# A change to a kernel

A Trainium2 kernel in raw Bass. Each change is traced through the code before it is run; then its result is given, and at the end why.

## The inputs

From the reference program:

~~~python
D_MODEL = 1024
BATCH = 1
SEQ = 512
DEPTH = 1
CHUNK = 64
A_HEADS = D_MODEL // 128
A_HEAD_DIM = 64
A_LEFT_CHUNKS = 8
A_BAND = A_LEFT_CHUNKS + 1
A_MAX_REL = 128
B_HEADS = D_MODEL // 128
B_Q_LORA = D_MODEL // 4
B_KV_LORA = D_MODEL // 8
B_NOPE = 64
B_ROPE = 32
B_V_DIM = 64
B_QK_DIM = B_NOPE + B_ROPE
ROPE_THETA = 10000.0
Q_BLOCK = 128
A_WIDTH = A_HEADS * A_HEAD_DIM
B_WIDTH = B_HEADS * B_V_DIM
D_MIX = A_WIDTH + B_WIDTH
IN_COLS = 3 * A_WIDTH + B_Q_LORA + B_KV_LORA + B_ROPE
D_FF = ((8 * D_MODEL // 3 + 127) // 128) * 128
EPS = 1e-6
NEG_INF = -1e30
CONV_WIDTH = D_MODEL // 2
RWKV_WIDTH = D_MODEL - CONV_WIDTH
RWKV_HEAD = 64
RWKV_HEADS = RWKV_WIDTH // RWKV_HEAD
CONV_K = 31
DECAY_LORA = 64
A_LORA = 64
GATE_LORA = 160
D_FF_2 = 2816
FFN_CONV_K = 3
N_RWKV_IN = 3 * RWKV_WIDTH + DECAY_LORA + A_LORA + GATE_LORA
N_IN = 2 * CONV_WIDTH + N_RWKV_IN
RMS_EPS = 1e-6
LN_EPS = 1e-5
LNX_EPS = 64e-5
_drawn_inputs = setup_inputs
def setup_inputs(seed=0):
    out = dict(first_inputs(seed))
    for name, value in second_inputs(seed + 1).items():
        if name != "x":
            out[name + "_2"] = value
    return out
def setup_inputs(seed=0):
    import zlib
    import numpy as np
    out = dict(_drawn_inputs(seed))
    spreads = {}
    factors = {'mix_norm': 4.59,
     'a_q_norm': 8.0,
     'a_k_norm': 8.0,
     'b_q_lat_norm': 8.0,
     'b_kv_lat_norm': 7.97,
     'b_q_nope_norm': 8.0,
     'b_q_rope_norm': 8.0,
     'b_k_nope_norm': 8.0,
     'b_k_rope_norm': 8.0,
     'ffn2_norm': 2.696,
     'mix_pre_g_2': 2.737,
     'mix_post_g_2': 3.769,
     'conv_dw_b_2': 7.093,
     'conv_ln_g_2': 15.96,
     'conv_ln_b_2': 37.096,
     'w2_2': 5.873,
     'k_k_2': 39.82,
     'k_a_2': 3.992,
     'lnx_g_2': 18.68,
     'lnx_b_2': 50.85,
     'ffn_pre_g_2': 2.869,
     'ffn_post_g_2': 4.144,
     'ffn_dw_b_2': 7.506}
    for name, (base, spread) in spreads.items():
        noise = np.random.default_rng([zlib.crc32(name.encode()), seed]).standard_normal(out[name].shape)
        drawn = base * np.exp(spread * noise) if base else spread * noise
        out[name] = __import__('jax').numpy.asarray(drawn.astype(out[name].dtype))
    for name, factor in factors.items():
        out[name] = (out[name] * factor).astype(out[name].dtype)
    return out
~~~

## The kernel

This version passes the check below. Parts that the changes do not touch are left out, as marked.

~~~python
from contextlib import ExitStack
import numpy as np
import concourse.bass as bass
from concourse import mybir
P = 128
T = 512
NT = T // P
D = 1024
KD = D // P
DFF = 2816
KF = DFF // P
CH = 64
NC = T // CH
RING = 4
SLAB = KD * P
DOWN_CUT = [(0, 8), (8, 16), (16, 22)]
CONV_K = 31
# ... lines 18 to 25 left out
SLABS = [("gu1", 2 * KF), ("down1", 24), ("in1", 16), ("uq", 2), ("ukv", 1), ("out1", 8),
         ("gu2", 2 * KF), ("down2", 24), ("in2", 23), ("out2", 8), ("up", 2 * KF), ("down3", 24)]
def starts(items):
    at, n = {}, 0
    for name, count in items:
        at[name] = n
        n += count
    return at, n
SLAB_AT, N_SLABS = starts(SLABS)
N_LOADS = -(-N_SLABS // RING) * RING
VEC_COLS = [("ffn1_norm", 8), ("mix_norm", 8), ("a_q_norm", 1), ("a_k_norm", 1), ("b_q_lat_norm", 2),
            ("b_kv_lat_norm", 1), ("b_q_nope_norm", 1), ("b_q_rope_norm", 1), ("b_k_nope_norm", 1),
            ("b_k_rope_norm", 1), ("ffn2_norm", 8), ("final_norm", 8), ("ada_b", 48),
# ... lines 39 to 43 left out
BOTH_COLS = [("ident", 128), ("head2", 2), ("ones", 1)]
BLOCK1_COLS = [("head4", 4), ("quarter", 1), ("swap", 128)]
BLOCK2_COLS = [("eye64", 64), ("su", 64), ("iu", 64), ("niu", 64), ("np0", 64), ("nq0", 64),
               ("off32", 64), ("off64", 64), ("center", 128), ("block", 128), ("mean512", 128), ("keep", 512)]
BOTH_AT, N_BOTH = starts(BOTH_COLS)
# ... lines 49 to 55 stand in the diff
RK_STEPS = ["tv", "tk tb tq", "ar+p0", "mr+mt", "q0", "q1 p1", "x", "p2+r1", "q2", "r2 q3", "r3", "rt1", "y1", "r4",
            "rt2", "y2", "r5", "w+z", "g+rho", "hd", "y", "d"]
def recurrence_plan():
    plan, made, unit = {}, 0, 0
    first = RK_STEPS.index("q0") + 1
    order = [(0, step) for step in RK_STEPS[:-1]] + [(1, step) for step in RK_STEPS[:first]] + [(0, RK_STEPS[-1])] + \
        [(1, step) for step in RK_STEPS[first:]]
    for half, step in order:
        for g in range(2):
            for item in step.split():
                parts = item.split("+")
# ... lines 67 to 102 left out
def build(nc, x_in, slabs, ada_in, vec_in, both_in, block1_in, block2_in, rope_in, relb_in, lora_in, g2b_in,
          y_out):
    ctx = ExitStack()
    with ctx:
# ... lines 107 to 127 left out
        mod_t, small_t = place("mod", 48 + 32), place("small", 256)
# ... lines 129 to 132 left out
        xT, h_hi, h_lo = tiles(xT_t, KD), tiles(hi_t, KD), tiles(lo_t, KD)
        w_raw, w_hi, w_lo = (tiles(t, RING, SLAB) for t in (wraw_t, whi_t, wlo_t))
        tmp = tiles(tmp_t, 6)
        act_hi, act_lo = tiles(acth_t, KF), tiles(actl_t, KF)
        def slot(name, at, n, dt=F32, w=T):
# ... lines 138 to 173 left out
        mid_a = slot("mid_a", 0, KD)
        mid_h = tiles(place("mid_h", KD * T, offset=h_at), KD)
        bank_pair = [ctx.enter_context(nc.psum_tensor(f"banks{i}", [P, 2 * T], F32)) for i in range(4)]
        bank = [bank_pair[i // 2][:, T * (i % 2):T * (i % 2) + T] for i in range(8)]
        def vec(k, j=0, n=1):
            return vec_t[:, VEC_AT[k] + j:VEC_AT[k] + j + n]
        def const(k):
            for t, at, cols in ((both_t, BOTH_AT, BOTH_COLS), (block1_t, BLOCK1_AT, BLOCK1_COLS),
                                (block2_t, BLOCK2_AT, BLOCK2_COLS)):
                if k in at:
                    return t[:, at[k]:at[k] + dict(cols)[k]]
# ... lines 185 to 189 left out
        n_std, n_rs = small_t[:, 0:4], small_t[:, 4:8]
        both_ms, both_std, both_rs2, both_rs = (small_t[:, 8 + 4 * i:12 + 4 * i] for i in range(4))
# ... lines 192 to 198 left out
        def S(name):
            if name not in sems:
                sems[name] = ctx.enter_context(nc.semaphore(name))
            return sems[name]
# ... lines 203 to 265 left out
        def _(sp):
            for dst, src in ((both_t, both_in), (vec_t, vec_in)):
                sp.dma_start(dst[:, :], src).then_inc(S("tables_in"), 16)
            for h in range(2):
                sp.dma_start(xT[:, 4 * h:4 * h + 4, :], x_in[:, 4 * h:4 * h + 4, :]).then_inc(S(f"x_in{h}"), 16)
                for r in (2 * h, 2 * h + 1):
                    sp.dma_start(w_raw[:, r, :], slabs[r]).then_inc(S(f"w_raw_in{r}"), 16)
            sp.dma_start(block1_t[:, :], block1_in).then_inc(S("block1_in"), 16)
            reordered, after = SLAB_AT["in2"] // RING, -(-SLAB_AT["out2"] // RING)
            with sp.Fori(1, reordered) as i:
                for r in range(RING):
                    sp.wait_ge(S("slab_done"), i * RING + (r + 1 - RING))
                    sp.dma_start(w_raw[:, r, :], slabs[i * RING + r]).then_inc(S(f"w_raw_in{r}"), 16)
            for n in range(reordered * RING, after * RING):
                sp.wait_ge(S("slab_done"), n + 1 - RING)
                sp.dma_start(w_raw[:, n % RING, :], slabs[slab_source(n)]).then_inc(S(f"w_raw_in{n % RING}"), 16)
            with sp.Fori(after, N_LOADS // RING) as i:
                for r in range(RING):
# ... lines 284 to 290 stand in the diff
        def _(pool):
            def split(n, r, loads):
                pool.wait_ge(S(f"w_raw_in{r}"), loads)
                pool.nop(nofuse=True)
                nc.gpsimd.tensor_scalar(w_hi[:, r, :], w_raw[:, r, :], 1.0, 1.0, ALU.mult, ALU.mult).then_inc(S("w_hi"), 1)
                pool.wait_ge(S("w_hi"), n + 1)
                nc.gpsimd.tensor_tensor(w_lo[:, r, :], w_raw[:, r, :], w_hi[:, r, :], ALU.subtract).then_inc(S("w_split"), 1)
            def normalise(t):
                _, _, L = pair_step(t)
                pool.wait_ge(S("row_recip"), t + 1)
# ... lines 301 to 308 stand in the diff
                    split(i * RING + r, r, i * 16 + 16)
            for n in range(before * RING, SLAB_AT["out1"] + 3):
                split(n, n % RING, 16 * (n // RING + 1))
            nc.gpsimd.memset(maskb[:, 0, :], 0.0).then_inc(S("mask_made"), 1)
            pool.wait_ge(S("mask_made"), 1)
            nc.gpsimd.memset(maskb[0:CH, 0, T - CH:T], -1e30).then_inc(S("mask_made"), 1)
            for t in range(8 * NT):
# ... lines 316 to 324 stand in the diff
            def passes(out, hi, lo, rhs_hi, rhs_lo, start, stop):
                mm(out, hi, rhs_hi, start=start, stop=False, skip_group_check=True)
                mm(out, hi, rhs_lo, start=False, stop=False, skip_group_check=True)
                return mm(out, lo, rhs_hi, start=False, stop=stop, skip_group_check=True)
            def product(out, n, r, act_h, act_l, ks=range(KD), first=0, start=True, stop=True, wait_k=None, at_slab=0):
                pe.wait_ge(S("w_split"), n + 1)
                for i, k in enumerate(ks):
                    if wait_k is not None:
                        wait_k(k)
                    w = slice(P * (at_slab + i), P * (at_slab + i) + P)
                    hi, lo = w_hi[:, r, w], w_lo[:, r, w]
                    a, b = start and i == 0, stop and i == len(ks) - 1
                    last = passes(out, hi, lo, act_h[:, first + k, :], act_l[:, first + k, :], a, b)
# ... lines 338 to 344 stand in the diff
                            wait_bank(n)
                            pe.wait_ge(S("w_split"), at + n + 1)
                        if n == 0:
                            wait_k(k)
                        w, r = slice(P * k, P * k + P), (at + n) % RING
# ... lines 350 to 357 stand in the diff
                mm(out, act_h[:, k, tok], w_lo[:, r, w], start=False, stop=False, skip_group_check=True)
                return mm(out, act_l[:, k, tok], w_hi[:, r, w], start=False, stop=stop, skip_group_check=True)
            def stat(out, square, mask, start, width):
                for t in range(NT):
                    last = mm(out[:, width * t:width * t + width], square[:, P * t:P * t + P], mask,
                              start=start and t == 0, stop=True, skip_group_check=True)
                return last
# ... lines 365 to 375 left out
            def norm_stats(name):
                if name == "ffnpre":
                    for j in range(KD):
                        pe.wait_ge(S("pre_square"), j + 1)
# ... lines 380 to 389 stand in the diff
                pe.wait_ge(S("gained_square"), 8)
                stat(bank[4], tmp[:, 3, :], const("ones"), False, 1).then_inc(S("gained_stat"), 1)
            def norm_spread(name):
                q = NORMS.index(name)
# ... lines 394 to 410 stand in the diff
            def down(name, o, done, done_at, norm):
                at = SLAB_AT[name]
                for m in range(KD):
                    if m >= 4:
                        pe.wait_ge(S(done), done_at + m - 3)
                    elif name == "down3":
# ... lines 417 to 424 left out
                if norm in LATE:
                    return
                norm_stats(norm)
                if norm == "mixpre":
                    gained_stats()
                    pe.wait_ge(S("both_rs"), 1)
                    spread(bank[6], both_rs, 1).then_inc(S("both_spread"), 1)
                    pe.wait_ge(S("norm_rs"), NORMS.index(norm) + 1)
                    spread(bank[5], n_rs, 1).then_inc(S("norm_spread"), 1)
                else:
                    norm_spread(norm)
            pe.wait_ge(S("tables_in"), 32)
# ... lines 437 to 459 left out
            for m in range(16):
                if m == 0:
                    first_two(at, after_norm("mix"), lambda n: pe.wait_ge(S("x_new"), 5 + n), "mix")
                elif 2 <= m < 12:
                    if m >= 4:
                        pe.wait_ge(S("in1_raw"), m - 3)
                    product(bank[m % 4], at + m, (at + m) % RING, h_hi, h_lo).then_inc(S("slab_done"), 1)
                elif m >= 12:
                    pe.wait_ge(S("w_split"), at + m + 1)
# ... lines 469 to 486 left out
            for t in range(14):
# ... lines 488 to 494 left out
                if t in (0, 3, 6):
                    pe.wait_ge(S("w_split"), n + 1)
# ... lines 497 to 611 left out
            def project(m):
                before = m - 4
# ... lines 614 to 621 left out
            def free_banks(name, g, half):
                _, b, _, parts = RK_PLAN[half, name, g]
                for bk in range(b, b + parts):
                    if bk in last_use:
                        before, value = last_use[bk]
# ... lines 627 to 709 left out
            def recurrence(half):
# ... lines 711 to 791 left out
                for c in range(1, NC - 1):
                    for g in range(2):
# ... lines 794 to 802 left out
                        src = mHD if c == 1 else mS
# ... lines 804 to 842 left out
            def conv_stats():
                for j in range(4):
                    pe.wait_ge(S("conv_square"), j + 1)
                    stat(bank[7], conv_square[j], const("ones"), j == 0, 1).then_inc(S("conv_stat"), 1)
            def conv_spread():
                pe.wait_ge(S("conv_rs"), 1)
                pe.wait_ge(S("conv_d"), 4)
                spread(bank[6], n_rs, 1).then_inc(S("conv_spread"), 1)
            first_two(at, after_norm("mixpre"), lambda n: pe.wait_ge(S("x_new"), 21 + n))
# ... lines 852 to 876 left out
            for m in range(4, KD):
                pe.wait_ge(S("mid_a"), m - 3)
                product(bank[m % 4], at + m, (at + m) % RING, h_hi, h_lo).then_inc(S("slab_done"), 1)
            norm_stats("mixpost")
            norm_spread("mixpost")
            norm_stats("ffnpre")
            norm_spread("ffnpre")
            at = SLAB_AT["up"]
            def up_pair(i, u):
                for m in range(2):
                    n = 2 * u + m
                    pe.wait_ge(S("taps"), i * 4 + (n + 1))
                    product(bank[n], i * 4 + (at + n), (at + n) % RING, h_hi, h_lo).then_inc(S("slab_done"), 1)
            first_two(at, after_norm("ffnpre"), lambda n: pe.wait_ge(S("taps"), n + 1))
            up_pair(0, 1)
            with pe.Fori(1, KF // 2) as i:
                up_pair(i, 0)
                up_pair(i, 1)
            down("down3", 2 * KF, "mid_h", 0, "ffnpost")
        @block.scalar
        def _(act):
            f = nc.scalar.activation
            def norm_squares(name, src, wait=None):
                if name == "ffnpre":
                    for j in range(KD):
                        wait(j)
                        if j >= 4:
                            act.wait_ge(S("pre_stat"), j - 3)
                        f(tmp[:, j % 4, :], src[:, j, :], ACT.Square).then_inc(S("pre_square"), 1)
                    act.wait_ge(S("pre_stat"), 8)
# ... lines 907 to 917 stand in the diff
                    if name == "mixpre":
                        if j >= 3:
# ... lines 920 to 939 stand in the diff
                        f(h_hi[:, j, :], tmp[:, 4 + j % 2, :], ACT.Copy).then_inc(S("norm_hi"), 1)
            def gate_up(name, o):
                with act.Fori(0, KF // 2) as i:
# ... lines 943 to 947 left out
            norm_squares("ffn1", xT, lambda j: act.wait_ge(S(f"x_in{j // 4}"), 16) if j % 4 == 0 else None)
# ... lines 949 to 954 left out
            norm_squares("mix", xT, lambda j: act.wait_ge(S("x_new"), j + 1))
            act.wait_ge(S("slab_done"), SLAB_AT["in1"])
# ... lines 957 to 962 left out
            for i, name in enumerate(IN1_RAW + LATENT_RAW):
# ... lines 964 to 967 left out
                if i == 3:
                    act.wait_ge(S("hd_stat"), 4)
                    f(hd_rs["lat"][:, 0:4], bank[7][:, 0:4], ACT.Sqrt, bias=EPS, scale=1.0 / 256).then_inc(S("hd_std"), 1)
                    f(hd_rs["lat"][:, 4:8], bank[7][:, 4:8], ACT.Sqrt, bias=EPS, scale=1.0 / 128).then_inc(S("hd_std"), 1)
                    f(hd_rs["lat"][:, 8:12], bank[7][:, 8:12], ACT.Sqrt, bias=EPS, scale=1.0 / 32).then_inc(S("hd_std"), 1)
                if i == 11:
                    act.wait_ge(S("hd_stat"), 12)
                    f(hd_rs["main"], bank[5][:, 0:64], ACT.Sqrt, bias=EPS, scale=1.0 / 64).then_inc(S("hd_std"), 1)
                if i == 21:
                    act.wait_ge(S("hd_stat"), 22)
                    up = hd_rs["up"]
                    f(up[:, 0:32], bank[7][:, 0:32], ACT.Sqrt, bias=EPS, scale=1.0 / 64).then_inc(S("hd_std"), 1)
                    f(up[:, 32:64], bank[7][:, 32:64], ACT.Sqrt, bias=EPS, scale=1.0 / 32).then_inc(S("hd_std"), 1)
                    f(up[:, 64:96], bank[7][:, 64:96], ACT.Sqrt, bias=EPS, scale=1.0 / 64).then_inc(S("hd_std"), 1)
                    act.dma_start(rope, rope_in).then_inc(S("rope_in"), 16)
            def softmax(t):
                _, _, L = pair_step(t)
# ... lines 985 to 991 left out
            def keep_turned(t):
                _, _, L = pair_step(t)
                for e in range(2) if t < late_steps else range(1):
# ... lines 995 to 997 left out
                    f(probT[t % 2][:, e, 0:L], bank[4 + e][:, 0:L], ACT.Copy).then_inc(S(f"probT{e}"), 1)
            def out_hi(p):
                act.wait_ge(S("values"), NT * p + NT)
                f(h_hi[:, p, :], bank[values_bank(p)][:, :], ACT.Copy).then_inc(S("o_hi"), 1)
# ... lines 1002 to 1013 left out
            norm_squares("ffn2", xT, lambda j: act.wait_ge(S("x_new"), 8 + j + 1))
            act.wait_ge(S("slab_done"), SLAB_AT["gu2"])
# ... lines 1016 to 1021 left out
            norm_squares("mixpre", xT, lambda j: act.wait_ge(S("x_new"), 16 + j + 1))
# ... lines 1023 to 1025 left out
            def raw_in(m):
                n, r = slab_of_shift(m), shift_rows(m)
                act.wait_ge(S("slab_done"), SLAB_AT["in2"] + n + 1)
                if m == 0:
                    act.wait_ge(S("keep_mu"), 1)
                f(shift_tile(m), bank[n % 4][r, :], ACT.Copy, scale=keep_mu[r, mu_of(m):mu_of(m) + 1]).then_inc(S("in2_raw"), 1)
            def gate_in(j):
                act.wait_ge(S("slab_done"), SLAB_AT["in2"] + conv_slab(j) + 2)
# ... lines 1034 to 1036 left out
            def move(name, dst, g, half, scale=1.0):
                act.wait_ge(S("rk_mm"), RK_PLAN[half, name, g][0])
                f(rows(dst, g), made_at(half, name, g), ACT.Copy, scale=scale).then_inc(S("rk_" + name), 1)
            def inverse_root(first, eps, scale, done):
                for g in range(2):
                    f(bank[6 + g][:, :], bank[6 + g][:, :], ACT.Ln, bias=eps, scale=scale).then_inc(S("rk_ln"), 1)
# ... lines 1043 to 1062 left out
            def decays(half, g):
# ... lines 1064 to 1066 left out
                f(upto, cum, ACT.Exp, scale=-DECAY).then_inc(S("rk_exp"), 1)
                f(inverse, cum, ACT.Exp, scale=DECAY).then_inc(S("rk_exp"), 1)
                f(before, without, ACT.Exp, scale=-DECAY).then_inc(S("rk_exp"), 1)
            def recurrence(half):
# ... lines 1071 to 1105 left out
                else:
# ... lines 1107 to 1110 left out
                    f(n_std, bank[7][:, 0:4], ACT.Sqrt, bias=1e-5, scale=1.0 / 512).then_inc(S("conv_std"), 1)
                    for j in range(4):
                        act.wait_ge(S("conv_t"), j + 1)
                        f(conv_out[:, j, :], conv_out[:, j, :], ACT.Silu, bias=vec("conv_ln_b", j)).then_inc(S("conv_silu"), 1)
# ... lines 1115 to 1154 left out
            recurrence(0)
            values_turned(1)
            recurrence(1)
# ... lines 1158 to 1164 stand in the diff
                    act.wait_ge(S("up_product"), i * 2 + (u + 1))
                    for m in range(2):
                        n = 2 * u + m
                        act.wait_ge(S("slab_done"), i * 4 + (SLAB_AT["up"] + n + 1))
                        w2 = vec_t[:, bass.ds(i * 12 + (VEC_AT["ffn_dw_w"] + 3 * n + 2), 1)]
                        b = vec_t[:, bass.ds(i * 4 + (VEC_AT["ffn_dw_b"] + n), 1)]
                        f(tmp[:, n, :], bank[n][:, :], ACT.Identity, bias=b, scale=w2).then_inc(S("tap2"), 1)
                    act.wait_ge(S("taps"), i * 4 + (4 + 2 * u + 1))
                    f(tmp[:, 2 * u, :], tmp[:, 2 * u, :], ACT.Silu).then_inc(S("up_silu"), 1)
            norm_squares("ffnpost", mid_h, lambda j: act.wait_ge(S("mid_h"), j + 1))
        @block.vector
        def _(dve):
            v = nc.vector
            step = [0]
            def link(ins):
                step[0] += 1
                ins.then_inc(S("vector_step"), 1)
                dve.wait_ge(S("vector_step"), step[0])
            def sum_squares(name, j):
                if not 1 <= j <= 6:
                    return
                q = SUMMED.index(name)
                dve.wait_ge(S("norm_square"), 8 * q + j + 1)
                if 6 * q + j > 1:
                    dve.wait_ge(S("norm_acc"), 6 * q + j - 1)
                v.tensor_tensor(tmp[:, 4, :], tmp[:, 4, :], tmp[:, j % 2, :], ALU.add).then_inc(S("norm_acc"), 1)
                if name == "mixpre":
# ... lines 1192 to 1194 left out
                    v.tensor_tensor(tmp[:, 5, :], tmp[:, 5, :], tmp[:, 2 + j % 2, :], ALU.add).then_inc(S("gained_acc"), 1)
            def norm_rs(name):
                q = NORMS.index(name)
                dve.wait_ge(S("norm_std"), q + 1)
# ... lines 1199 to 1229 stand in the diff
                    dve.wait_ge(S("norm_hi"), 8 * HI_AT[name] + j + 1)
                    t = tmp[:, 4 + j % 2, :]
                    if name in shf:
                        v.scalar_tensor_tensor(out=h_lo[:, j, :], in0=t, scalar=shf[name][:, j:j + 1], in1=h_hi[:, j, :],
                                               op0=ALU.add, op1=ALU.subtract).then_inc(S("norm_lo"), 1)
                    else:
                        v.tensor_tensor(h_lo[:, j, :], t, h_hi[:, j, :], ALU.subtract).then_inc(S("norm_lo"), 1)
# ... lines 1237 to 1243 stand in the diff
                lo(KD - 1)
            def norm_add(name, src):
                norm_rs(name)
# ... lines 1247 to 1254 stand in the diff
                dve.wait_ge(S(product), i * 2 + ((o if product == "ff_product" else 0) + u + 3))
                hi = acth_t[:, bass.ds(at * T, T)]
                v.tensor_copy(hi, t).then_inc(S("act_hi"), 1)
                dve.wait_ge(S("act_hi"), i * 2 + (o + u + 1))
                v.tensor_tensor(actl_t[:, bass.ds(at * T, T)], t, hi, ALU.subtract).then_inc(S("act_lo"), 1)
            def gate_up(name, o):
                at = SLAB_AT[name]
                with dve.Fori(0, KF // 2) as i:
# ... lines 1263 to 1274 left out
            def modulation(a, loads, u):
                dve.wait_ge(S(f"ada_in{u}"), loads)
                v.tensor_tensor_reduce(out=adaw[:, u, :], in0=adaw[:, u, :], in1=silc, scale=1.0, scalar=0.0,
                                       op0=ALU.mult, op1=ALU.add, accum_out=mod_sum).then_inc(S("ada_row"), 1)
# ... lines 1279 to 1281 left out
            def gains_made():
                link(v.tensor_tensor(mod, mod, vec("ada_b", 0, 48), ALU.add))
                link(v.scalar_tensor_tensor(out=gs["mixpre"], in0=mod[:, 8:16], scalar=1.0, in1=vec("mix_pre_g", 0, 8),
                                            op0=ALU.add, op1=ALU.mult))
                v.tensor_tensor(gs["mixpre"], gs["mixpre"], vec("final_norm", 0, 8), ALU.mult)
                v.scalar_tensor_tensor(out=gs["ffnpre"], in0=mod[:, 32:40], scalar=1.0, in1=vec("ffn_pre_g", 0, 8),
                                       op0=ALU.add, op1=ALU.mult)
                v.tensor_tensor(gp["mixpost"], mod[:, 16:24], vec("mix_post_g", 0, 8), ALU.mult)
                v.tensor_tensor(gp["ffnpost"], mod[:, 40:48], vec("ffn_post_g", 0, 8), ALU.mult)
            def add_half(o, at, n_slabs, scale, norm):
                for m in range(KD):
                    sum_squares(norm, m - 1)
                    dve.wait_ge(S("slab_done"), at + n_slabs * (m + 1))
# ... lines 1295 to 1302 stand in the diff
                    dve.wait_ge(S(name), _ + 1)
            dve.wait_ge(S("tables_in"), 32)
# ... lines 1305 to 1319 stand in the diff
            def apply(dst, gain, scale=None):
                r = applied[0]
                dve.wait_ge(S("hd_spread"), r + 1)
                ins = v.scalar_tensor_tensor(out=dst, in0=dst, scalar=gain, in1=bank[spread_bank(r)],
# ... lines 1324 to 1326 left out
            def split_latent(src, hi, lo):
                link(v.tensor_copy(hi, src))
                v.tensor_tensor(lo, src, hi, ALU.subtract).then_inc(S("cq_split"), 1)
            dest = [cq[:, 0, :], cq[:, 1, :], ckv[:, 0, :], kr[:, 0, :]] + [qa[:, j, :] for j in range(4)] + \
                   [ka[:, j, :] for j in range(4)] + [va[:, t, :] for t in range(NT)]
            link(v.tensor_scalar(gain_q[:, 0:1], vec("a_q_norm"), 64.0 ** -0.5, None, ALU.mult))
            link(v.tensor_scalar(gain_q[:, 1:2], vec("b_q_nope_norm"), 96.0 ** -0.5, None, ALU.mult))
            link(v.tensor_scalar(gain_q[:, 2:3], vec("b_q_rope_norm"), 96.0 ** -0.5, None, ALU.mult))
            for m in range(16):
                if m == 12:
                    dve.wait_ge(S("hd_std"), 4)
                    v.reciprocal(hd_rs["main"], hd_rs["main"]).then_inc(S("hd_rs"), 1)
                    for j in range(4):
                        apply(qa[:, j, :], gain_q[:, 0:1]).then_inc(S("hd_applied"), 1)
                    for j in range(2):
                        apply(ka[:, j, :], vec("a_k_norm")).then_inc(S("hd_applied"), 1)
                dve.wait_ge(S("slab_done"), SLAB_AT["in1"] + (m + 1 if m < 12 else 16))
                if m < 12:
                    v.tensor_tensor(dest[m], bank[m % 4], rs_copy, ALU.mult).then_inc(S("in1_raw"), 1)
                else:
                    v.tensor_scalar(dest[m], bank[m % 4], n_rs[:, m - 12:m - 11], None, ALU.mult).then_inc(S("in1_raw"), 1)
                if m == 5:
                    dve.wait_ge(S("hd_std"), 3)
                    v.reciprocal(hd_rs["lat"], hd_rs["lat"]).then_inc(S("hd_rs"), 1)
                if m == 6:
# ... lines 1352 to 1354 left out
                    apply(cq[:, 1, :], vec("b_q_lat_norm", 1)).then_inc(S("hd_applied"), 1)
# ... lines 1356 to 1358 left out
                    apply(ckv[:, 0, :], vec("b_kv_lat_norm")).then_inc(S("hd_applied"), 1)
                    dve.wait_ge(S("hd_applied"), 2)
                    split_latent(ckv[:, 0, :], ckv_hi[:, 0, :], ckv_lo[:, 0, :])
                if m == 8:
                    apply(kr[:, 0, :], vec("b_k_rope_norm")).then_inc(S("hd_applied"), 1)
# ... lines 1364 to 1366 left out
            for t in range(14):
                if t in (2, 5, 13):
                    dve.wait_ge(S("slab_done"), SLAB_AT["uq"] + (2, 5, 13).index(t) + 1)
# ... lines 1370 to 1373 left out
                if 1 <= t < 3:
                    apply(ka[:, t + 1, :], vec("a_k_norm")).then_inc(S("hd_applied"), 1)
            dve.wait_ge(S("hd_std"), 7)
            v.reciprocal(hd_rs["up"], hd_rs["up"]).then_inc(S("hd_rs"), 1)
            def late_norm(j):
                if j < 10:
                    if j < 4:
                        dst, gain = qn[:, j, :], gain_q[:, 1:2]
                    elif j < 6:
                        dst, gain = qr[:, j - 4, :], gain_q[:, 2:3]
                    else:
                        dst, gain = kn[:, j - 6, :], vec("b_k_nope_norm")
                    apply(dst, gain).then_inc(S("hd_applied"), 1)
# ... lines 1387 to 1394 left out
                v.tensor_tensor(m, m, tmp[:, 4, :], ALU.add).then_inc(S("roped"), 1)
                dve.wait_ge(S("roped"), k + 1)
            def score_max(t):
                p, _, L = pair_step(t)
                for e in range(2):
# ... lines 1400 to 1407 left out
                    added = relb[:, b, T - L:T] if p < 4 else maskb[:, 0, T - L:T]
                    last = v.tensor_tensor_reduce(out=prob[:, 2 * (t % 4) + e, 0:L], in0=bank[2 * (t % 2) + e][:, 0:L],
                                                  in1=added, scale=1.0, scalar=LOWEST, op0=ALU.add, op1=ALU.max,
                                                  accum_out=of_step(row_max, t)[:, e:e + 1])
                link(last)
                v.tensor_scalar(of_step(row_nmax, t), of_step(row_max, t), -1.0, None, ALU.mult).then_inc(S("row_nmax"), 1)
            def row_recip(t):
                dve.wait_ge(S("probs"), 2 * t + 2)
                v.reciprocal(of_step(row_sum, t), of_step(row_sum, t)).then_inc(S("row_recip"), 1)
            def keep_turned(t):
                _, _, L = pair_step(t)
# ... lines 1419 to 1422 left out
            def out_lo(p):
                dve.wait_ge(S("o_hi"), p + 1)
                v.tensor_tensor(h_lo[:, p, :], bank[values_bank(p)][:, :], h_hi[:, p, :], ALU.subtract).then_inc(S("o_lo"), 1)
            for i in range(8 * NT + 4):
# ... lines 1427 to 1432 left out
                if 1 <= i <= 8 * NT:
                    row_recip(i - 1)
                if 1 <= i <= 13:
# ... lines 1436 to 1444 stand in the diff
                modulation(a, 16 * (a // 2 + 1), a % 2)
            gains_made()
            add_half(16, SLAB_AT["down2"], 3, 0.5, "mixpre")
            dve.wait_ge(S("block1_in"), 32)
            norm_split("mixpre", gs["mixpre"])
            v.tensor_scalar(keep_mu, vec("mu", 0, 15), -1.0, 1.0, ALU.mult, ALU.add).then_inc(S("keep_mu"), 1)
            link(v.tensor_scalar(omka, vec("k_a", 0, 4), -1.0, 1.0, ALU.mult, ALU.add))
            def shifted(m):
                r, dst = shift_rows(m), shift_tile(m)
                dve.wait_ge(S("in2_raw"), m + 1)
                v.scalar_tensor_tensor(out=dst[:, 1:T], in0=bank[slab_of_shift(m) % 4][r, 0:T - 1], scalar=vec("mu", mu_of(m))[r, :],
                                       in1=dst[:, 1:T], op0=ALU.mult, op1=ALU.add).then_inc(S("in2_shifted"), 1)
# ... lines 1457 to 1459 left out
            def masked(dst, src, mask, g):
                return v.tensor_tensor(rows(dst, g), src, every_chunk(const(mask)), ALU.mult)
            def keys(half, g):
# ... lines 1463 to 1465 left out
                v.tensor_scalar(keys_of[half][g], rk_k[:, 2 * half + g, :], vec("k_k", 2 * half + g), None, ALU.mult)\
                    .then_inc(S("rk_kk"), 1)
            def prepare(half, g):
# ... lines 1469 to 1475 left out
                v.tensor_tensor(without, cum, rk_w[half][:, g, :], ALU.subtract).then_inc(S("rk_cum"), 1)
# ... lines 1477 to 1494 left out
            def convolve(n):
                for k, j in taps[done[0]:done[0] + n]:
                    w, out, before = vec("conv_w", CONV_K * j + k), tap_sum(k, j), tap_sum(k - 1, j)
                    if k == 0:
# ... lines 1499 to 1501 left out
                        v.tensor_scalar(out, tap_source(k, j), w, vec("conv_b", j), ALU.mult, ALU.add).then_inc(S("conv"), 1)
# ... lines 1503 to 1509 left out
            def factors(half, g):
# ... lines 1511 to 1513 left out
                upto, inverse, before = decay_of[half][g]
# ... lines 1515 to 1521 left out
                v.tensor_tensor(w_, kn_, before, ALU.mult).then_inc(S("rk_factors"), 1)
            def recurrence(half):
# ... lines 1524 to 1540 left out
                for g in range(2):
                    dve.wait_ge(S("rk_p0"), n0 + g + 1)
                    v.tensor_tensor(rows(mR, g), rows(mP, g), every_chunk(const("eye64")), ALU.add).then_inc(S("rk_r0"), 1)
# ... lines 1544 to 1595 left out
                if half:
                    dve.wait_ge(S("conv_std"), 1)
                    v.reciprocal(n_rs, n_std).then_inc(S("conv_rs"), 1)
# ... lines 1599 to 1604 left out
                for c in range(1, NC - 1):
                    for g in range(2):
                        dve.wait_ge(S(f"rk_step{g}"), (NC - 2) * half + c)
                        dve.wait_ge(S("rk_hd"), n0 + g + 1)
                        v.scalar_tensor_tensor(out=mS[:, g, CH * (c + 1):CH * (c + 2)], in0=bank[6 + g][:, CH * c:CH * c + CH],
                                               scalar=d_end[half][:, 8 * g + c:8 * g + c + 1], in1=mHD[:, g, CH * c:CH * c + CH],
                                               op0=ALU.mult, op1=ALU.add).then_inc(S(f"rk_state{g}"), 1)
# ... lines 1612 to 1621 left out
            def final_norm(j):
                if j == 0:
                    dve.wait_ge(S("norm_spread"), NORMS.index("mixpre") + 1)
# ... lines 1625 to 1652 left out
            def mix_split(j):
                src = conv_out[:, j, :] if j < 4 else rk_r[:, j - 4, :]
                link(v.tensor_copy(h_hi[:, j, :], src))
                v.tensor_tensor(h_lo[:, j, :], src, h_hi[:, j, :], ALU.subtract).then_inc(S("mix_split"), 1)
# ... lines 1657 to 1663 left out
            out(1)
            dve.wait_ge(S("rk_out"), 4)
            for j in range(4, 8):
# ... lines 1667 to 1674 stand in the diff
            with dve.Fori(0, KF // 2) as i:
                for u in range(2):
                    for m in range(2):
# ... lines 1678 to 1680 left out
                        v.scalar_tensor_tensor(out=tmp[:, n, 1:T], in0=bank[n][:, 0:T - 1], scalar=w[1], in1=tmp[:, n, 1:T],
                                               op0=ALU.mult, op1=ALU.add).then_inc(S("tap1"), 1)
                        dve.wait_ge(S("tap1"), i * 4 + (n + 1))
                        v.scalar_tensor_tensor(out=tmp[:, n, 2:T], in0=bank[n][:, 0:T - 2], scalar=w[0], in1=tmp[:, n, 2:T],
                                               op0=ALU.mult, op1=ALU.add).then_inc(S("taps"), 1)
                    dve.wait_ge(S("up_silu"), i * 2 + (u + 1))
                    dve.wait_ge(S("taps"), i * 4 + (4 + 2 * u + 2))
                    dve.wait_ge(S("act_lo"), i * 2 + (2 * KF + u + 1))
                    v.tensor_tensor(tmp[:, 4 + u, :], tmp[:, 2 * u, :], tmp[:, 2 * u + 1, :], ALU.mult).then_inc(S("up_product"), 1)
# ... lines 1690 to 1697 stand in the diff
def _slabs(w, order=None):
    k, m = w.shape[0] // P, w.shape[1] // P
    return w.reshape(k, P, m, P).transpose(2, 1, 0, 3).reshape(m, P, k * P)
def _layout(inp):
# ... lines 1702 to 1738 left out
    pair = lambda v, n: _columns(np.tile(v, n), 1)
# ... lines 1740 to 1779 left out
~~~

## The check

Each version is built for the chip and then run in the instruction-level simulator with its race detector on. The run must end, and the outputs must be finite and agree with the reference within bounds. A version can fail by a data race, a semaphore race, a deadlock, NaN or inf, wrong values, a read of memory that it has not written, or a refusal by the build. The simulator fills memory that was never written with NaN and refuses most reads of bytes that still belong to an earlier tile. The race detector takes semaphore waits and drains, with what follows from them, as order. Queue order serves between TensorE's matmuls and transposes, except in the row-tile case below; on another engine it does not order a compute instruction's write after an earlier compute instruction's read, whatever the distance. It also counts as data races, when nothing orders them, two engines on one PSUM bank and 32-partition quadrant, reads included; two matmuls from different row tiles of one tiling mode into one bank and quadrant; and two Pool instructions in which different Q7 cores both read or both write the same 16 partitions, the cores being counted from each operand's start partition. A wait on an engine's compute instruction covers its earlier compute instructions. Most reads of SBUF or PSUM bytes last written under another tensor's name are refused, padding included.

## Change 1, to the kernel above

~~~diff
--- before.py
+++ after.py
@@ -49,7 +49,7 @@
 BLOCK1_AT, N_BLOCK1 = starts(BLOCK1_COLS)
 BLOCK2_AT, N_BLOCK2 = starts(BLOCK2_COLS)
 HI_AT = {"ffn1": 0, "mix": 1, "ffn2": 2, "mixpre": 3, "ffnpre": 4}
-SCALED_AT = {"ffn1": 0, "mix": 1, "ffn2": 2, "mixpre": 3, "mixpost": 4, "ffnpre": 5, "ffnpost": 6}
+SCALED_AT = {"mixpre": 0, "mixpost": 1, "ffnpre": 2, "ffnpost": 3}
 NORMS = ["ffn1", "mix", "ffn2", "mixpre", "mixpost", "ffnpre", "ffnpost"]
 LATE = ["ffn1", "mix", "ffn2"]
 SUMMED = [n for n in NORMS if n != "ffnpre"]
@@ -284,7 +284,7 @@
                     sp.wait_ge(S("slab_done"), i * RING + (r + 1 - RING))
                     sp.dma_start(w_raw[:, r, :], slabs[i * RING + r]).then_inc(S(f"w_raw_in{r}"), 16)
             for j in range(KD):
-                sp.wait_ge(S("norm_lo"), 8 * NORMS.index("ffnpost") + j + 1)
+                sp.wait_ge(S(("x_even", "x_odd")[j % 2]), 4 + j // 2 + 1)
                 sp.dma_start(y_out[:, j, :], xT[:, j, :]).then_inc(S("y_out"), 16)
             sp.wait_ge(S("y_out"), 16 * KD)
         @block.gpsimd
@@ -301,8 +301,10 @@
                 for e in range(2):
                     p = prob[:, 2 * (t % 4) + e, 0:L]
                     nc.gpsimd.tensor_scalar(p, p, of_step(row_sum, t)[:, e:e + 1], None, ALU.mult).then_inc(S("probs_normed"), 1)
-            for r in range(RING):
-                split(r, r, 16)
+            def add(name, src):
+                for j in range(1, KD, 2):
+                    pool.wait_ge(S("norm_t"), 8 * SCALED_AT[name] + j + 1)
+                    nc.gpsimd.tensor_tensor(xT[:, j, :], xT[:, j, :], src[:, j, :], ALU.add).then_inc(S("x_odd"), 1)
             before = SLAB_AT["out1"] // RING
             with pool.Fori(1, before) as i:
                 for r in range(RING):
@@ -316,9 +318,18 @@
                 normalise(t)
             for n in range(SLAB_AT["out1"] + 3, (before + 2) * RING):
                 split(n, n % RING, 16 * (n // RING + 1))
-            with pool.Fori(before + 2, N_LOADS // RING) as i:
+            added = (SLAB_AT["up"] + 3) // RING
+            with pool.Fori(before + 2, added) as i:
                 for r in range(RING):
                     split(i * RING + r, r, i * 16 + 16)
+            for n in range(added * RING, (added + 1) * RING):
+                if n == SLAB_AT["up"] + 3:
+                    add("mixpost", mid_a)
+                split(n, n % RING, 16 * (n // RING + 1))
+            with pool.Fori(added + 1, N_LOADS // RING) as i:
+                for r in range(RING):
+                    split(i * RING + r, r, i * 16 + 16)
+            add("ffnpost", mid_h)
         @block.tensor
         def _(pe):
             mm = nc.tensor.matmul
@@ -338,7 +349,7 @@
                 return last
             def first_two(at, wait_k, wait_bank, late=None):
                 for k in range(KD):
-                    if late and k == 5:
+                    if late == "mix" and k == 5:
                         norm_stats(late)
                     for n in range(2):
                         if k == 0:
@@ -350,8 +361,10 @@
                         last = passes(bank[n], w_hi[:, r, w], w_lo[:, r, w], h_hi[:, k, :], h_lo[:, k, :], k == 0, k == KD - 1)
                         if k == KD - 1:
                             last.then_inc(S("slab_done"), 1)
-                if late:
+                if late == "mix":
                     norm_spread(late)
+                elif late:
+                    norm_stats(late)
             def turned_passes(out, act_h, act_l, k, t, r, half, start, stop):
                 tok, w = slice(P * t, P * t + P), slice(T * half, T * half + T)
                 mm(out, act_h[:, k, tok], w_hi[:, r, w], start=start, stop=False, skip_group_check=True)
@@ -380,10 +393,10 @@
                         stat(bank[7], tmp[:, j % 4, :], const("ones"), j == 0, 1).then_inc(S("pre_stat"), 1)
                     return
                 q = SUMMED.index(name)
+                pe.wait_ge(S("norm_square"), 8 * q + 8)
+                stat(bank[7], tmp[:, 1, :], const("ones"), True, 1).then_inc(S("norm_stat"), 1)
                 pe.wait_ge(S("norm_acc"), 6 * q + 6)
-                stat(bank[7], tmp[:, 4, :], const("ones"), True, 1).then_inc(S("norm_stat"), 1)
-                pe.wait_ge(S("norm_square"), 8 * q + 8)
-                stat(bank[7], tmp[:, 1, :], const("ones"), False, 1).then_inc(S("norm_stat"), 1)
+                stat(bank[7], tmp[:, 4, :], const("ones"), False, 1).then_inc(S("norm_stat"), 1)
             def gained_stats():
                 pe.wait_ge(S("gained_acc"), 6)
                 stat(bank[4], tmp[:, 5, :], const("ones"), True, 1).then_inc(S("gained_stat"), 1)
@@ -394,17 +407,19 @@
                 pe.wait_ge(S("norm_rs"), q + 1)
                 spread(bank[6], n_rs, 1).then_inc(S("norm_spread"), 1)
             def after_norm(name):
-                q = NORMS.index(name)
+                q = HI_AT[name]
                 return lambda k: pe.wait_ge(S("norm_lo"), 8 * q + k + 1)
             def gate_up(name, o, norm):
                 at = SLAB_AT[name]
-                def pair(i, u):
+                def pair(i, u, late=None):
                     pe.wait_ge(S("ff_product"), i * 2 + (o + u + 1))
                     for m in range(2):
                         n = 2 * u + m
                         product(bank[n], i * 4 + (at + n), (at + n) % RING, h_hi, h_lo).then_inc(S("slab_done"), 1)
+                        if n == 2 and late:
+                            norm_spread(late)
                 first_two(at, after_norm(norm), lambda n: pe.wait_ge(S("ff_product"), o + 1), norm)
-                pair(0, 1)
+                pair(0, 1, norm)
                 with pe.Fori(1, KF // 2) as i:
                     pair(i, 0)
                     pair(i, 1)
@@ -907,11 +922,7 @@
                     f(n_std, bank[7][:, 0:4], ACT.Sqrt, bias=EPS, scale=1.0 / D).then_inc(S("norm_std"), 1)
                     return
                 q = SUMMED.index(name)
-                for j in range(KD):
-                    if wait is not None:
-                        wait(j)
-                    if j and name in ("ffn1", "mix"):
-                        norm_hi(name, j - 1)
+                def square(j):
                     if j >= 3:
                         act.wait_ge(S("norm_acc"), 6 * q + j - 2)
                     f(tmp[:, j % 2 if j else 4, :], src[:, j, :], ACT.Square).then_inc(S("norm_square"), 1)
@@ -920,20 +931,43 @@
                             act.wait_ge(S("gained_acc"), j - 2)
                         f(tmp[:, 2 + j % 2 if j else 5, :], src[:, j, :], ACT.Square, scale=vec("final_norm", j))\
                             .then_inc(S("gained_square"), 1)
-                if name in LATE:
-                    for j in range(KD) if name == "ffn2" else (KD - 1,):
-                        norm_hi(name, j)
+                if name == "ffn1":
+                    act.wait_ge(S("tables_in"), 32)
+                    for h in range(2):
+                        for j in range(4 * h, 4 * h + 4):
+                            wait(j)
+                            late_hi(name, j)
+                            if j % 2:
+                                slab_hi(j // 2)
+                        if h == 0:
+                            square(0)
+                    for j in range(1, KD):
+                        square(j)
+                else:
+                    for j in range(KD):
+                        wait(j)
+                        if name == "mix":
+                            late_hi(name, j)
+                        if name == "ffn2" and j == KD - 1:
+                            for i in range(KD):
+                                late_hi(name, i)
+                        if name not in LATE and j == KD - 2:
+                            f(small_t[:, 254:255], small_t[:, 255:256], ACT.Sqrt)
+                        square(j)
                 act.wait_ge(S("norm_stat"), 2 * q + 2)
                 f(n_std, bank[7][:, 0:4], ACT.Sqrt, bias=EPS, scale=1.0 / D).then_inc(S("norm_std"), 1)
                 if name == "mixpre":
                     act.wait_ge(S("both_ms"), 1)
                     f(both_std, both_ms, ACT.Sqrt, bias=EPS, scale=1.0 / D).then_inc(S("both_std"), 1)
-            def norm_hi(name, only=None):
-                for j in range(KD) if only is None else (only,):
+            def late_hi(name, j):
+                gain = vec({"ffn1": "ffn1_norm", "mix": "mix_norm", "ffn2": "ffn2_norm"}[name], j)
+                f(h_hi[:, j, :], xT[:, j, :], ACT.Copy, scale=gain).then_inc(S("norm_hi"), 1)
+            def slab_hi(n):
+                act.wait_ge(S(f"w_raw_in{n}"), 16)
+                f(w_hi[:, n, :], w_raw[:, n, :], ACT.Copy).then_inc(S("w_hi"), 1)
+            def norm_hi(name):
+                for j in range(KD):
                     act.wait_ge(S("norm_t"), 8 * SCALED_AT[name] + j + 1)
-                    if name in LATE:
-                        f(h_hi[:, j, :], tmp[:, 2 + j % 2, :], ACT.Copy).then_inc(S("norm_hi"), 1)
-                        continue
                     if name in shf:
                         f(h_hi[:, j, :], tmp[:, 4 + j % 2, :], ACT.Identity, bias=shf[name][:, j:j + 1]).then_inc(S("norm_hi"), 1)
                     else:
@@ -1158,7 +1192,7 @@
             centred(1)
             centred_rs(1)
             norm_squares("mixpost", mid_a, lambda j: act.wait_ge(S("mid_a"), j + 1))
-            norm_squares("ffnpre", xT, lambda j: act.wait_ge(S("norm_lo"), 8 * NORMS.index("mixpost") + j + 1))
+            norm_squares("ffnpre", xT, lambda j: act.wait_ge(S(("x_even", "x_odd")[j % 2]), j // 2 + 1))
             norm_hi("ffnpre")
             with act.Fori(0, KF // 2) as i:
                 for u in range(2):
@@ -1199,31 +1233,24 @@
                 v.reciprocal(n_rs, n_std).then_inc(S("norm_rs"), 1)
                 if name == "mixpre":
                     dve.wait_ge(S("norm_rs"), q + 1)
-                    link(v.tensor_tensor(both_ms, n_rs, n_rs, ALU.mult))
                     dve.wait_ge(S("gained_stat"), 2)
-                    v.tensor_tensor(both_ms, both_ms, bank[4][:, 0:4], ALU.mult).then_inc(S("both_ms"), 1)
+                    link(v.tensor_tensor(bank[4][:, 4:8], bank[4][:, 0:4], n_rs, ALU.mult))
+                    v.tensor_tensor(both_ms, bank[4][:, 4:8], n_rs, ALU.mult).then_inc(S("both_ms"), 1)
                     dve.wait_ge(S("both_std"), 1)
-                    link(v.reciprocal(both_rs2, both_std))
-                    v.tensor_tensor(both_rs, both_rs2, n_rs, ALU.mult).then_inc(S("both_rs"), 1)
+                    link(v.reciprocal(bank[4][:, 8:12], both_std))
+                    v.tensor_tensor(both_rs, bank[4][:, 8:12], n_rs, ALU.mult).then_inc(S("both_rs"), 1)
                     dve.wait_ge(S("both_spread"), 1)
                     return
                 dve.wait_ge(S("norm_spread"), q + 1)
-            def gained(name, gain, j):
-                at = 8 * NORMS.index(name)
-                if j >= 2:
-                    dve.wait_ge(S("norm_lo"), at + j - 1)
-                if name != "ffn1":
-                    dve.wait_ge(S("x_new"), 16 if name == "ffn2" else j + 1)
-                v.tensor_scalar(tmp[:, 2 + j % 2, :], xT[:, j, :], gain[:, j:j + 1], None, ALU.mult).then_inc(S("norm_t"), 1)
             def late_rs(name, dst):
                 norm_rs(name)
                 v.tensor_copy(dst, bank[6]).then_inc(S("rs_copied"), 1)
                 dve.wait_ge(S("rs_copied"), LATE.index(name) + 1)
-            def gained_lo(name, j):
-                if j < 0:
-                    return
+            def late_lo(name, j):
+                gain = vec({"ffn1": "ffn1_norm", "mix": "mix_norm", "ffn2": "ffn2_norm"}[name], j)
                 dve.wait_ge(S("norm_hi"), 8 * HI_AT[name] + j + 1)
-                v.tensor_tensor(h_lo[:, j, :], tmp[:, 2 + j % 2, :], h_hi[:, j, :], ALU.subtract).then_inc(S("norm_lo"), 1)
+                v.scalar_tensor_tensor(out=h_lo[:, j, :], in0=xT[:, j, :], scalar=gain, in1=h_hi[:, j, :],
+                                       op0=ALU.mult, op1=ALU.subtract).then_inc(S("norm_lo"), 1)
             def norm_split(name, gain):
                 norm_rs(name)
                 def lo(j):
@@ -1237,7 +1264,7 @@
                 for j in range(KD):
                     if j >= 2:
                         lo(j - 2)
-                        dve.wait_ge(S("norm_lo"), 8 * NORMS.index(name) + j - 1)
+                        dve.wait_ge(S("norm_lo"), 8 * HI_AT[name] + j - 1)
                     v.scalar_tensor_tensor(out=tmp[:, 4 + j % 2, :], in0=xT[:, j, :], scalar=gain[:, j:j + 1], in1=bank[6][:, :],
                                            op0=ALU.mult, op1=ALU.mult).then_inc(S("norm_t"), 1)
                 lo(KD - 2)
@@ -1247,8 +1274,10 @@
                 for j in range(KD):
                     v.scalar_tensor_tensor(out=src[:, j, :], in0=src[:, j, :], scalar=gp[name][:, j:j + 1], in1=bank[6][:, :],
                                            op0=ALU.mult, op1=ALU.mult).then_inc(S("norm_t"), 1)
+                    if j % 2:
+                        continue
                     dve.wait_ge(S("norm_t"), 8 * SCALED_AT[name] + j + 1)
-                    v.tensor_tensor(xT[:, j, :], xT[:, j, :], src[:, j, :], ALU.add).then_inc(S("norm_lo"), 1)
+                    v.tensor_tensor(xT[:, j, :], xT[:, j, :], src[:, j, :], ALU.add).then_inc(S("x_even"), 1)
             def hidden(i, u, o, product):
                 t = tmp[:, 4 + u, :]
                 at = i * 2 + u
@@ -1295,8 +1324,8 @@
                     v.scalar_tensor_tensor(out=xT[:, m, :], in0=bank[m % 4][:, :], scalar=scale, in1=xT[:, m, :],
                                            op0=ALU.mult, op1=ALU.add).then_inc(S("x_new"), 1)
                     if norm == "mix":
-                        gained(norm, vec("mix_norm", 0, 8), m)
-                        gained_lo(norm, m - 1)
+                        if m:
+                            late_lo(norm, m - 1)
             for name, n in (("ff_product", 2), ("act_lo", 2), ("taps", 4), ("up_product", 2)):
                 for _ in range(n):
                     v.memset(small_t[:, 255:256], 0.0).then_inc(S(name), 1)
@@ -1305,15 +1334,18 @@
             for j in range(KD):
                 if j % 4 == 0:
                     dve.wait_ge(S(f"x_in{j // 4}"), 16)
-                gained("ffn1", vec("ffn1_norm", 0, 8), j)
+                late_lo("ffn1", j)
+                if j % 2:
+                    n = j // 2
+                    dve.wait_ge(S("w_hi"), n + 1)
+                    v.tensor_tensor(w_lo[:, n, :], w_raw[:, n, :], w_hi[:, n, :], ALU.subtract).then_inc(S("w_split"), 1)
+            for j in range(1, 7):
                 sum_squares("ffn1", j)
-                gained_lo("ffn1", j - 1)
-            gained_lo("ffn1", KD - 1)
             late_rs("ffn1", tmp[:, 0, :])
             dve.wait_ge(S("silu_c"), 1)
             gate_up("gu1", 0)
             add_half(0, SLAB_AT["down1"], 3, 0.5, "mix")
-            gained_lo("mix", KD - 1)
+            late_lo("mix", KD - 1)
             rs_copy = vb[:, 0, :]
             late_rs("mix", rs_copy)
             applied = [0]
@@ -1436,9 +1468,7 @@
                     late_norm(i - 1)
             add_half(8, SLAB_AT["out1"], 1, 1.0, "ffn2")
             for j in range(KD):
-                gained("ffn2", vec("ffn2_norm", 0, 8), j)
-                gained_lo("ffn2", j - 1)
-            gained_lo("ffn2", KD - 1)
+                late_lo("ffn2", j)
             late_rs("ffn2", tmp[:, 0, :])
             gate_up("gu2", KF)
             for a in range(2 * KF, 48):
@@ -1667,8 +1697,8 @@
                 mix_split(j)
             for m in range(KD):
                 dve.wait_ge(S("slab_done"), SLAB_AT["out2"] + m + 1)
+                v.tensor_copy(mid_a[:, m, :], bank[m % 4][:, :]).then_inc(S("mid_a"), 1)
                 sum_squares("mixpost", m - 1)
-                v.tensor_copy(mid_a[:, m, :], bank[m % 4][:, :]).then_inc(S("mid_a"), 1)
             dve.wait_ge(S("x_final"), 8)
             norm_add("mixpost", mid_a)
             norm_split("ffnpre", gs["ffnpre"])
@@ -1690,8 +1720,8 @@
                     hidden(i, u, 2 * KF, "up_product")
             for m in range(KD):
                 dve.wait_ge(S("slab_done"), SLAB_AT["down3"] + 3 * (m + 1))
+                v.tensor_copy(mid_h[:, m, :], bank[m % 4][:, :]).then_inc(S("mid_h"), 1)
                 sum_squares("ffnpost", m - 1)
-                v.tensor_copy(mid_h[:, m, :], bank[m % 4][:, :]).then_inc(S("mid_h"), 1)
             norm_add("ffnpost", mid_h)
 def _columns(v, n):
     return np.ascontiguousarray(np.asarray(v).reshape(n, P).T)
~~~

### Trace

1. The hunks, in order:
- `SCALED_AT` is renumbered for `norm_t`: mixpre 0, mixpost 1, ffnpre 2, ffnpost 3.
- SP output waits move from `norm_lo` to `x_even`/`x_odd`.
- Pool loses `split(r, r, 16)` for slabs 0..3 and gains `add` on odd `xT` columns. Its split loop is cut at slab up+3.
- PE: `first_two` runs late stats after both slabs, and the late spread follows slab 2. `norm_stats` order is swapped in bank 7. `after_norm` uses `HI_AT`.
- ACT: `square`, `late_hi` and `slab_hi` are new, the last writing `w_hi` and incrementing `w_hi`. A dummy Sqrt reads `small_t` column 255 and writes column 254.
- DVE: bank 4 columns 4:12 become scratch. `late_lo` reads `xT`. Even adds signal `x_even`. DVE makes `w_lo` for slabs 0..3 with `w_split`. Copies to `mid_a`/`mid_h` precede `sum_squares`.

2. `norm_t` counts. The printed increments are now only in `norm_split` and `norm_add`, in the order mixpre, mixpost, ffnpre, ffnpost. Eight each give bases 0, 8, 16, 24, which match the new table. `norm_lo` comes from ffn1, mix, ffn2, mixpre, ffnpre at 0, 8, 16, 24, 32, which is `HI_AT`. Both families agree.

3. Pool placement of `add("mixpost")`. The starts are down1 44, in1 68, uq 84, ukv 86, out1 87, gu2 95, down2 139, in2 163, out2 186, up 194. So `SLAB_AT["up"] + 3` = 197, `added` = 49, `before` = 21. The Fori covers 23..48 (slabs 92..195), the plain loop covers 196..199, and the add comes before 197. Could it block what it waits for? The mixpost scaling needs out2, slabs 186..193, which are all split earlier. No cycle. `N_LOADS` is 264, and the final add follows slab 263, whose load needs `slab_done` 260; that precedes the end of down3.

4. Are odd `xT` columns ordered? Pool waits `norm_t` 8+j+1 before reading `mid_a`. ffnpre squares on ACT wait `x_odd` j//2+1: j=1 waits 1, j=7 waits 4. DVE `norm_split("ffnpre")` starts after `norm_std`, which follows those squares. SP waits 4+j//2+1, giving 5..8. Reads are ordered on both sides.

5. ACT `late_hi`. For ffn2 all eight sit at j=7, after `x_new` 16, so out1 has finished reading `h_hi`. For mix, j waits `x_new` j+1, by when gu1's matmuls are done. `late_lo` waits `norm_hi`, which covers DVE's own write of `xT` through ACT's wait. Legal operands: a [P,1] vec scalar and SBUF tensors.

6. PE statistics. `stat(bank[7], tmp[:, 1, :], ..., True, 1)` opens the group at t=0, and the tmp 4 pass accumulates on the same columns. The waits `norm_square` 8q+8 and `norm_acc` 6q+6 stand before their reads. In `pair(0, 1, norm)` the spread to bank 6 waits `norm_rs`; DVE reaches that through ACT's `norm_std`, independently of slab 3. No deadlock. `ff_product` starts at 2 from the memsets, enough for both pairs.

7. Bank 4 scratch: each DVE instruction has at most one PSUM input and fp32 columns, and follows `gained_stat` 2. The first result is linked before its read; the reciprocal also. The dummy Sqrt reads column 255, written by the early memsets, long before mixpre and with DVE waits between. Other users of column 254 may be in left-out lines. Nothing printed conflicts.

8. Now slabs 0..3. The semaphore `w_hi` used to be raised by Pool alone. It is now raised by ACT four times, then by Pool from slab 4. DVE does `dve.wait_ge(S("w_hi"), n + 1)`, n=3 waiting for 4. Can Pool's first increment arrive before ACT's fourth?

ACT's second half runs late_hi(4), late_hi(5), slab_hi(2), late_hi(6), late_hi(7), slab_hi(3). slab_hi(3) first waits `w_raw_in3` 16. So `norm_hi` 8 comes before `w_hi` 4.

DVE: late_lo(7) waits `norm_hi` 8 and raises `norm_lo` to 8; only then does it wait `w_hi` 4.

PE `first_two` on slabs 0 and 1 waits `w_split` 1 and 2 and `norm_lo` up to 8 at k=7. It then raises `slab_done` to 1. Nothing there waits `w_split` 3 or 4.

SP at i=1, r=0 waits `slab_done` 4+(0+1-4)=1 and loads slab 4. Pool at i=1, r=0 waits `w_raw_in0` 32 and issues its `w_hi` increment.

The chain from `norm_lo` 8 to Pool's increment never passes through slab_hi(3). It carries `w_hi` 3 only.

9. Consequence. With `w_hi` at 3 from ACT, Pool's slab 4 increment can make it 4. DVE's wait for 4 then passes while `w_hi[:, 3, :]` is unwritten. Two increments unordered with each other can meet the same wait. In ordinary timing ACT's slab_hi(3) comes far sooner than a PE pass plus a DMA, since the Trainium skill's DMA page puts fixed DMA cost near 2 µs; values would usually be right, but timing is not order. A `slab_hi(3)` that comes late exposes it.

10. The same for `w_split`. Pool waits `w_hi` 5, which needs all five increments, so its own wait is sound. But its `w_split` increment is unordered with DVE's fourth, which comes after a 512 by 2 wide subtraction. PE's wait for `w_split` 4, for slab 3, can be met by DVE's three plus Pool's one. Nothing printed closes it. PE's lines before the first `gate_up` are partly left out, so an extra wait there cannot be seen, though none is implied by the printed diff.

11. Remaining: the copies before `sum_squares` leave `mid_a`/`mid_h` counts unchanged, and PE's `mid_a` waits for m-3 still match. Removing `norm_lo` waits on tmp 2 and 3 goes with removing their writers.

12. Weighing: the counts, adds and banks hold. The ordering gap in `w_hi` at 4, with `w_split` at 4 behind it, exists on every schedule as missing order, and is met in the first feed-forward. The forecast is a semaphore race there; a data race on `w_hi[:, 3, :]` would be its sequel.

Verdict before the run: it fails with a semaphore race (chance of passing: 17 in 100).

### Result

The version failed with a semaphore race.

~~~text
SemaphoreRace: Pool (I-278) increments semaphore 112:w_hi from 4 to 5 and is not ordered after DVE (I-8722)'s wait for it >= 4, which can be met by Activation (I-7640) (incremented it to 4) and also by this update: on hardware the wait may pass after either.
~~~

## Trying a fix

Steps 8 and 9 already find this fault: Pool (I-278) takes `w_hi` from 4 to 5 on slab 4, while DVE (I-8722) may still await Activation (I-7640), the fourth `slab_hi`. Step 10 names the twin on `w_split`. Pool must follow DVE's fourth `w_split`, which closes both.

~~~diff
--- before.py
+++ after.py
@@ -307,4 +307,5 @@
                     nc.gpsimd.tensor_tensor(xT[:, j, :], xT[:, j, :], src[:, j, :], ALU.add).then_inc(S("x_odd"), 1)
             before = SLAB_AT["out1"] // RING
+            pool.wait_ge(S("w_split"), RING)
             with pool.Fori(1, before) as i:
                 for r in range(RING):
~~~

Before Pool splits anything, only DVE raises `w_split`, so Pool's wait for 4 needs all four subtractions. Each follows DVE's wait on `w_hi`, so Pool's first increments of both semaphores come after the earlier counts. DVE, ACT and SP need nothing from Pool for slabs 0 to 3, so no cycle appears and no count moves. The main risk is a later race that this message hid, perhaps one involving left-out uses of `small_t` or bank 4. Chance of passing: 85 in 100.

The patched version passed the check.

The run confirms that the added wait removes the `w_hi` race; the patched version was not run on a chip. It cures the fault and keeps the change. Pool gives up splitting slab 4 before DVE has subtracted slab 3. "names the twin on `w_split`" is false as a hazard: PE's wait for 4 follows `norm_stats` and its wait on `norm_acc`, which DVE raises only after its fourth `w_split`. No printed place needs a like wait.

## Why change 1 failed

The message shows the rule, for increments of 1 as here: an increment that a wait does not count must be ordered after that wait, or after the increments that it does count, unless the waiting engine already knows those by another chain. Pool's increment for slab 4 is ordered after neither DVE's wait for 4 nor ACT's fourth increment. Before the change Pool alone raised `w_hi`, one slab after another, so no second source existed.

The Trainium skill's page "Trainium Architecture — The Big Picture" says engines synchronise only through semaphores, so a chip could pass DVE's wait early and read `w_hi[:, 3, :]` unwritten. No run shown observed such an early pass.

The trace in hindsight. The forecast was right. Step 8 decided it, by following the chain from `norm_lo` 8 to Pool's increment and finding that it guarantees `w_hi` 3 only. The printed slab starts and 264 loads recount as written. Step 10 is false where it says that nothing printed closes the gap at PE's wait for `w_split` 4. Before that wait, `first_two` runs `norm_stats(late)`, which waits for `norm_acc` 6, and DVE raises that after its fourth `w_split` increment. So three DVE increments and one of Pool's cannot meet the wait. Step 12 repeats that gap. Step 1 is too wide about PE: for `"mix"`, `first_two` still runs the statistics at `k == 5` and the spread at its own end. Step 6 is false for ffn1 where it calls `norm_rs` independent of slab 3: ACT squares columns 1 to 7 after `slab_hi(3)`, and DVE sums those of columns 1 to 6 after its subtraction for slab 3. That dependence makes no deadlock. Step 7 leaned on unseen users of column 254. The pass of the patched version settles this for the checker, along with the adds and bank 4 scratch.

To carry over. When the first increments of a shared counting semaphore move to another engine, check, for every wait for the moved counts, that the old engine's next increment is ordered after that wait or after the increments that it counts, or that the waiting engine already knows those by another chain, following each chain to the exact count it guarantees.
